# A change to a kernel

A Trainium2 kernel in Tile. Each change is traced through the code before it is run; then its result is given, and at the end why.

## The inputs

From the reference program:

~~~python
D_MODEL = 1024
BATCH = 1
SEQ = 512
DEPTH = 1
CHUNK = 128
A_GROUPS = 8
A_WIDTH = 1024
A_GROUP_DIM = A_WIDTH // A_GROUPS
N_HEADS = 8
N_KV_HEADS = 2
HEAD_DIM = 128
IDX_HEADS = 8
IDX_DIM = 64
TOPK_MAX = 256
Q_BLOCK = 128
ROPE_THETA = 500000.0
ROT_DIM = HEAD_DIM // 4
IDX_ROT_DIM = IDX_DIM // 4
D_FF = -(-8 * D_MODEL // (3 * 256)) * 256
EPS = 1e-6
NEG_INF = -1e30
IN_SIZES = (A_WIDTH, A_WIDTH, N_HEADS * HEAD_DIM, N_KV_HEADS * HEAD_DIM,
            N_KV_HEADS * HEAD_DIM, IDX_HEADS * IDX_DIM, IDX_DIM, IDX_HEADS,
            D_MODEL, D_MODEL)
IN_COLS = sum(IN_SIZES)
kernel_name = "hybrid_gated_gmlp_dsa_block"
_drawn_inputs = setup_inputs
def setup_inputs(seed: int = 0) -> dict:
    key = jax.random.key(seed)
    ks = jax.random.split(key, 24)
    f32 = jnp.float32
    nrm = lambda k_, shape, scale: jax.random.normal(k_, shape, f32) * scale
    d = D_MODEL
    x = jax.random.normal(ks[0], (BATCH, SEQ, d), f32)
    c = jax.random.normal(ks[1], (BATCH, d), f32)
    offset = jax.random.randint(ks[2], (BATCH, 1), 0, 1024, dtype=jnp.int32)
    positions = offset + jnp.arange(SEQ, dtype=jnp.int32)[None, :]
    return {
        "x": x,
        "c": c,
        "positions": positions,
        "w_ada": nrm(ks[3], (DEPTH, d, 6 * d), 0.5 * d ** -0.5),
        "b_ada": nrm(ks[4], (DEPTH, 6 * d), 0.02),
        "norm1_g": 1.0 + nrm(ks[5], (DEPTH, d), 0.02),
        "w_in": nrm(ks[6], (DEPTH, d, IN_COLS), d ** -0.5),
        "gmlp_ln_g": 1.0 + nrm(ks[7], (DEPTH, A_WIDTH), 0.02),
        "gmlp_ln_b": nrm(ks[8], (DEPTH, A_WIDTH), 0.02),
        "gmlp_w_s": nrm(ks[9], (DEPTH, A_GROUPS, CHUNK, CHUNK), 0.5 * CHUNK ** -0.5),
        "gmlp_b_s": 1.0 + nrm(ks[10], (DEPTH, A_GROUPS, CHUNK), 0.02),
        "idx_k_ln_g": 1.0 + nrm(ks[11], (DEPTH, IDX_DIM), 0.02),
        "idx_k_ln_b": nrm(ks[12], (DEPTH, IDX_DIM), 0.02),
        "w_proj_a": nrm(ks[13], (DEPTH, A_WIDTH, d), A_WIDTH ** -0.5),
        "w_proj_b": nrm(ks[14], (DEPTH, N_HEADS * HEAD_DIM, d), (N_HEADS * HEAD_DIM) ** -0.5),
        "w_out": nrm(ks[15], (DEPTH, d, d), d ** -0.5),
        "norm2_g": 1.0 + nrm(ks[16], (DEPTH, d), 0.02),
        "w_ffn_in": nrm(ks[17], (DEPTH, d, 2 * D_FF), d ** -0.5),
        "w_ffn_out": nrm(ks[18], (DEPTH, D_FF, d), D_FF ** -0.5),
        "final_norm_g": 1.0 + nrm(ks[19], (d,), 0.02),
    }
def setup_inputs(seed=0):
    import zlib
    import numpy as np
    out = dict(_drawn_inputs(seed))
    spreads = {}
    factors = {'b_ada': 2.858,
     'norm1_g': 8.0,
     'gmlp_ln_g': 8.0,
     'gmlp_ln_b': 8.0,
     'gmlp_b_s': 8.0,
     'idx_k_ln_g': 8.0,
     'idx_k_ln_b': 8.0,
     'norm2_g': 8.0,
     'final_norm_g': 2.837}
    for name, (base, spread) in spreads.items():
        noise = np.random.default_rng([zlib.crc32(name.encode()), seed]).standard_normal(out[name].shape)
        drawn = base * np.exp(spread * noise) if base else spread * noise
        out[name] = __import__('jax').numpy.asarray(drawn.astype(out[name].dtype))
    for name, factor in factors.items():
        out[name] = (out[name] * factor).astype(out[name].dtype)
    return out
~~~

## The kernel

This version passes the check below. Parts that the changes do not touch are left out, as marked.

~~~python
import math
from collections import deque
from contextlib import ExitStack
import concourse.bass as bass
import concourse.tile as tile
from concourse import mybir
from concourse._compat import with_exitstack
F32 = mybir.dt.float32
F32R = mybir.dt.float32r
I32 = mybir.dt.int32
AF = mybir.ActivationFunctionType
OP = mybir.AluOpType
AX = mybir.AxisListType
S = 512
D = 1024
DFF = 2816
EPS = 1e-6
# ... lines 18 to 23 left out
def block_kernel(ctx: ExitStack, tc: tile.TileContext, x, positions, w_ada, b_ada, w_in,
                 gmlp_ln_g, gmlp_ln_b, gmlp_w_s, gmlp_b_s, w_proj_a, w_proj_b,
                 w_out, w_ffn_in, w_ffn_out, final_norm_g, small, consts, out):
    nc = tc.nc
    T, V, A, P, SY = nc.tensor, nc.vector, nc.scalar, nc.gpsimd, nc.sync
    ctx.enter_context(tc.manual_schedule())
    base = ctx.enter_context(tc.tile_pool(name="base", bufs=1))
    psum = ctx.enter_context(tc.tile_pool(name="psum", bufs=1, space=bass.MemoryType.PSUM))
    x, out = x[0], out[0]
    w_ada, w_in, w_ffn_in, w_ffn_out = w_ada[0], w_in[0], w_ffn_in[0], w_ffn_out[0]
    w_pa, w_pb, w_o = w_proj_a[0], w_proj_b[0], w_out[0]
    def bank(k, name="bank"):
        return psum.tile([128, 512], F32, name=name, tag=f"b{k}", bufs=1)
# ... lines 37 to 45 left out
    stream, wseq, chunk = [], [], {}
# ... lines 47 to 49 left out
    def add_w(src, kts, c0, n, lo=None, where=None):
        stream.append(dict(kind="w", src=src, kts=kts, c0=c0, n=n, lo=lo or V, where=where))
        wseq.append(len(stream) - 1)
        return len(stream) - 1
    def add_m(dma, fn, early=False, mid=True):
        stream.append(dict(kind="m", fn=fn, dma=dma, early=early, mid=mid and not early))
        return len(stream) - 1
    def issue(i):
        e = stream[i]
# ... lines 59 to 62 left out
        elif e["kind"] == "m" and e["mid"]:
            raw = mid.tile([128, 1024], F32, name="mraw", tag="A2", bufs=1)
        else:
            raw = base.tile([128, 1024], F32, name="raw", tag="raw", bufs=RAWB)
# ... lines 67 to 70 left out
        k0, nk, n = e["kts"][0], len(e["kts"]), e["n"]
        src = e["src"][k0 * 128:(k0 + nk) * 128, :]
# ... lines 73 to 75 left out
        for c0, cn in (e["c0"] if isinstance(e["c0"], tuple) else ((e["c0"], n),)):
            SY.dma_start(v[:, :, o:o + cn], src[:, c0:c0 + cn].rearrange("(j p) n -> p j n", p=128))
            o += cn
    def prep(i):
        e = stream[i]
# ... lines 81 to 83 left out
        m = len(e["kts"]) * e["n"]
        if e["where"] is None:
            hi = base.tile([128, 1024], F32R, name="hi", tag="hi", bufs=3)
            lo = base.tile([128, 1024], F32R, name="lo", tag="lo", bufs=3)
        else:
            t = ffn[0].tile([128, 2, 1024], F32R, name="wx", tag=e["where"], bufs=1)
            hi, lo = t[:, 0], t[:, 1]
        A.activation(hi[:, :m], e["raw"][:, :m], AF.Copy)
        if e["lo"] == "later":
            e["do"] = lambda: V.tensor_sub(lo[:, :m], e["raw"][:, :m], f(hi[:, :m]))
        else:
            e["lo"].tensor_sub(lo[:, :m], e["raw"][:, :m], f(hi[:, :m]))
        chunk[i] = (e["view"](hi), e["view"](lo))
    def ensure(upto):
        upto = min(upto, len(stream) - 1, st["limit"] - 1)
        while True:
            for i in range(st["prep"], min(st["prep"] + 16, len(stream), st["limit"])):
                if "raw" in stream[i]:
                    continue
                if room(i):
                    issue(i)
                elif stream[i]["kind"] == "w" or not stream[i]["mid"]:
# ... lines 106 to 110 left out
    def room(i):
        e = stream[i]
        pend = stream[st["prep"]:i]
# ... lines 114 to 118 left out
    def get(i, ahead=2):
        k = wseq.index(i)
        ensure(wseq[min(k + ahead, len(wseq) - 1)])
        return chunk[i]
# ... lines 123 to 133 left out
    mid = mid_stack.enter_context(tc.tile_pool(name="mid", bufs=1))
    ffn = []
    def s2pair(k, dt=F32R, name="s2"):
        return base.tile([128, 2, S], dt, name=f"{name}{k}", tag=f"S2_{k}", bufs=1)
    wa = w_ada.rearrange("(p j) n -> p j n", j=8)
    accw = mid.tile([128, 2, 2, 256], F32, name="accw", tag="P0", bufs=1)
    UNITS = ((0, 1), (1, 1), (2, 2), (4, 2), (6, 2))
    def mac(o, w, j, first):
        if first:
            V.tensor_scalar(o, w, cs[:, j:j + 1], None, op0=OP.mult)
        else:
            V.scalar_tensor_tensor(o, w, cs[:, j:j + 1], o, op0=OP.mult, op1=OP.add)
    def mod_w(u):
        k0, nk = UNITS[u]
        n = 128 * nk
        nj = 4 // nk
        for j0 in range(0, 8, nj):
            def dma(raw, j0=j0):
                v = raw.rearrange("p (j s n) -> p j s n", j=nj, s=2)
                for s in range(2):
                    SY.dma_start(v[:, :, s, :], wa[:, j0:j0 + nj, s * D + k0 * 128:s * D + k0 * 128 + n])
# ... lines 155 to 159 left out
    acc = {}
    def mod_sec(sec):
        for half in range(2):
            for q in range(4):
                def dma(raw, half=half, q=q):
                    v = raw.rearrange("p (j n) -> p j n", j=2)
                    SY.dma_start(v, wa[:, 2 * q:2 * q + 2, sec * D + half * 512:sec * D + (half + 1) * 512])
                def fn(raw, half=half, q=q):
                    if q == 0:
                        acc[sec, half] = base.tile([128, 512], F32, name="acc", tag="acc", bufs=2)
                    v = raw.rearrange("p (j n) -> p j n", j=2)
                    for j in range(2):
                        mac(acc[sec, half], v[:, j], 2 * q + j, q == 0 and j == 0)
                    if q == 3:
                        ah = None
                        if sec == 5:
                            return
                        if sec == 2:
                            ah = t512("ah", F32R)
                            al = base.tile([128, 512], F32R, name="al", tag="acc", bufs=2)
                            V.tensor_copy(ah, acc[sec, half])
                            V.tensor_sub(al, acc[sec, half], f(ah))
                            acc[sec, half] = al
                        sec_done.append((sec, half, tick[0] + 1, ah))
                yield dma, fn
    def group(src, c0, n=256, K=8, mods=None, pool=False, where=None, nm=1, mraw=True):
        ids = []
        for k0 in range(0, K, 4):
            ids.append(add_w(src, list(range(k0, min(K, k0 + 4))), c0, n,
                             P if pool == 2 or pool and k0 % 8 == 0 else V, where.pop(0) if where else None))
            for _ in range(nm):
                m = next(mods, None) if mods is not None else None
                if m is not None:
                    add_m(*m, mid=mods is mm_ and mraw)
        return ids
    W1M, W1 = [], []
    mods1 = [mod_w(u) for u in range(len(UNITS))]
    for c in "00w11w2222w33w33w44w44ww":
        if c == "w":
            W1.append(add_w(w_in, [len(W1)], ((3072, 256), (3584, 512)), 768, "later"))
        else:
            W1M.append(add_m(*next(mods1[int(c)]), True))
    W_Q = [group(w_in, 2048 + 256 * g) for g in range(2)]
    W_VKI = [add_w(w_in, kts, ((3328, 256), (4096, 72)), 328) for kts in ([0, 1, 2], [3, 4, 5], [6, 7])]
    W_Q += [group(w_in, 2048 + 256 * g) for g in range(2, 4)]
    def mods_mid():
        for sec in (2, 3, 4):
            yield from mod_sec(sec)
    mm_ = mods_mid()
    W_AV = [group(w_in, 1024 + 256 * g, pool=True) for g in range(4)]
    W_AU = [group(w_in, 256 * g, pool=2) for g in range(4)]
    W_GA, W_PA = [], []
    for g in range(4):
        W_GA.append(group(w_in, 4168 + 256 * g, mods=mm_, pool=2))
        W_PA.append(group(w_pa, 256 * g, mods=mm_, pool=2))
# ... lines 215 to 223 stand in the diff
        wh = ["E5", "E6", "E0", "E1"] if g == 0 else None
# ... lines 225 to 231 stand in the diff
    xt = []
    for i in range(4):
        t = base.tile([128, D], F32, name=f"x{i}", tag=f"X{i}", bufs=1)
        SY.dma_start(t, x[i * 128:(i + 1) * 128, :])
        xt.append(t)
        if i == 0:
            SY.dma_start(cst[:, 0:128], consts[:, 0:128])
        if i in (0, 2):
            issue(W1M[i // 2])
    posi = mid.tile([128, 128], I32, name="posi", tag="A0", bufs=1)
    P.dma_start(posi, positions)
    sm = base.tile([128, 64], F32, name="sm")
    mhalf = base.tile([128, 8], F32, name="mhalf")
    ones = mid.tile([128, 128], F32, name="ones", tag="A3", bufs=1)
    onesr = base.tile([128, 128], F32R, name="onesr")
    P.memset(mhalf, -0.5)
    P.memset(ones, 1.0)
    V.tensor_copy(onesr, ones)
    def t512(name, dt=F32):
        return base.tile([128, 512], dt, name=name, tag="t512", bufs=3)
    def rstd(dst, src, n, scale):
        P.tensor_scalar(dst, src, scale, EPS, op0=OP.mult, op1=OP.add)
        P.tensor_tensor(dst, dst, mhalf[:, :n], op=OP.pow)
    def split(hi, lo, src):
        A.activation(hi, src, AF.Copy)
        V.tensor_sub(lo, src, f(hi))
# ... lines 258 to 260 left out
    ch = chain.append
    ch(lambda: V.tensor_copy(posf, posi))
    ch(lambda: V.tensor_scalar(ang, posf, freq, None, op0=OP.mult))
    ch(lambda: V.tensor_scalar(nl, ang, float(1.0 / (2 * math.pi)), MAGIC, op0=OP.mult, op1=OP.add))
    ch(lambda: V.tensor_scalar(nl, nl, -MAGIC, None, op0=OP.add))
    ch(lambda: V.tensor_scalar(nh, nl, MAGIC * 2048.0, None, op0=OP.add))
    ch(lambda: V.tensor_scalar(nh, nh, -MAGIC * 2048.0, None, op0=OP.add))
    ch(lambda: V.tensor_sub(nl, nl, nh))
    for pi, which in ((0, nh), (0, nl), (1, nh), (1, nl), (2, nh), (2, nl), (3, nh)):
        ch(lambda pi=pi, which=which: V.scalar_tensor_tensor(ang, which, -TWO_PI[pi], ang, op0=OP.mult, op1=OP.add))
    for cmp, sgn in ((OP.is_gt, -1.0), (OP.is_lt, 1.0)):
        ch(lambda cmp=cmp, sgn=sgn: V.tensor_scalar(t0, ang, -sgn * math.pi, sgn * 2 * math.pi, op0=cmp, op1=OP.mult))
        ch(lambda: V.tensor_add(ang, ang, t0))
    ch(lambda: V.tensor_scalar(ang, ang, 3.1415925, -3.1415925, op0=OP.min, op1=OP.max))
    ch(lambda: V.scalar_tensor_tensor(nl, ang, -1.0, ang, op0=OP.mult, op1=OP.max))
    ch(lambda: V.tensor_scalar(nl, nl, -1.0, math.pi / 2, op0=OP.mult, op1=OP.add))
# ... lines 277 to 279 left out
    P.memset(tab["i"][:, 0], 1.0)
    P.memset(tab["i"][:, 1], 0.0)
    def sines():
        A.activation(sn[:, 0:3:2], nl[:, None, :].to_broadcast([128, 2, 128]), AF.Sin)
        A.activation(sn[:, 1], ang, AF.Sin, scale=-1.0)
        A.activation(sn[:, 3], ang, AF.Sin)
    def table_dma(b):
        o = slice(b * 128, (b + 1) * 128)
        for h in range(2):
            SY.dma_start(tab["q"][h * 16:(h + 1) * 16, :, o], sn[b * 32:b * 32 + 16, 2 * h:2 * h + 2, :])
            for q in range(2):
                SY.dma_start(tab["i"][q * 64 + h * 8:q * 64 + h * 8 + 8, :, o],
                            sn[b * 32:b * 32 + 16:2, 2 * h:2 * h + 2, :])
    def run_chain(n):
        for _ in range(n):
            if chain:
                chain.pop(0)()
    junk = mid.tile([128, D], F32, name="junk", tag="P1", bufs=1)
    ss1 = sm[:, 0:4]
    for b_ in (bsc1, bsc2):
        V.tensor_scalar(b_, b_, 1.0, None, op0=OP.add)
    Gc = base.tile([128, 2, 16], F32, name="Gc")
    gate_b = {1: base.tile([128, D], F32, name="gate1b", tag="gate", bufs=1)}
    def sec_tasks(flush=False):
        tick[0] += 1
        while sec_done:
            sec, half, t, ah = sec_done[0]
            if t == tick[0] and not flush:
                break
            sec_done.pop(0)
            a = acc[sec, half]
            p = bank(mbank[0], "mod")
            if sec in (2, 5):
                T.matmul(p, onesr, ah, start=True, stop=False)
                T.matmul(p, onesr, a, start=False, stop=True)
                d = gate_b[1 if sec == 2 else 2][:, half * 512:(half + 1) * 512]
                V.tensor_add(d, d, p)
                continue
            for k in range(4):
                T.transpose(p[:, k * 128:(k + 1) * 128], a[:, k * 128:(k + 1) * 128], ident)
            o = slice(half * 4, half * 4 + 4)
            if sec == 3:
                d = Gc[:, 1, 8 + half * 4:12 + half * 4]
                V.tensor_reduce(d, p.rearrange("p (k n) -> p k n", k=4), op=OP.add, axis=AX.X)
                V.tensor_add(d, d, bsh2[:, o])
            else:
                d = Gc[:, 1, half * 4:half * 4 + 4]
                V.tensor_reduce(d, p.rearrange("p (k n) -> p k n", k=4), op=OP.add, axis=AX.X)
                V.tensor_add(d, d, bsc2[:, o])
                V.tensor_mul(d, d, n2c[:, o])
    mbank = [7]
# ... lines 331 to 334 left out
    def unit_of(kt):
        return next((u for u, (k0, _) in enumerate(UNITS) if k0 == kt), None)
    def stage_M(kt):
        u = unit_of(kt)
        if u is None:
            return None
        nk = UNITS[u][1]
        pm = bank(7, "modS")
# ... lines 343 to 347 left out
    def stage_T(kt):
        pt = bank(6, "xT")
        for i in range(4):
            T.transpose(pt[:, i * 128:(i + 1) * 128], xt[i][:, kt * 128:(kt + 1) * 128], ident)
        return pt
    def stage_G(kt, pm):
        if pm is None:
            return
        nk = UNITS[unit_of(kt)][1]
        o = slice(kt, kt + nk)
# ... lines 358 to 360 left out
    def stage_E(kt, pt):
        g, sh = G1[:, 1, kt:kt + 1], G1[:, 0, kt:kt + 1]
        A.activation(hT[kt][0], pt, AF.Identity, scale=g, bias=sh)
        hf = hfs[kt] = t512("hf")
        A.activation(hf, pt, AF.Identity, scale=g, bias=sh)
    warm = bank(0, "warm")
    for _ in range(30):
        T.matmul(warm[:, :128], ident, ident, start=True, stop=True)
    def norm1(i):
        A.activation(junk, xt[i], AF.Square, accum_out=ss1[:, i:i + 1])
        rstd(ss1[:, i:i + 1], ss1[:, i:i + 1], 1, 1.0 / D)
    norm1(0)
    for i in range(4):
# ... lines 374 to 381 left out
        if i < 2:
            A.activation(xt[i], xt[i], AF.Copy, scale=ss1[:, i:i + 1])
        else:
            V.tensor_scalar(xt[i], xt[i], ss1[:, i:i + 1], None, op0=OP.mult)
    ensure(W1[0])
    stream[W1[0]]["do"]()
    stage_E(0, stage_T(0))
    pk = [bank(4, "k0"), bank(5, "k1")]
    pqi = [bank(i, f"qi{i}") for i in range(4)]
# ... lines 391 to 393 left out
    for kt in range(8):
        hi, lo = chunk[W1[kt]]
# ... lines 396 to 399 left out
        wl = [(hi[:, 0, m * 128:(m + 1) * 128], lo[:, 0, m * 128:(m + 1) * 128]) for m in range(6)]
# ... lines 401 to 410 left out
        if kt < 7:
            stage_G(kt + 1, nx[0])
            stage_E(kt + 1, nx[1])
            stream[W1[kt + 1]]["do"]()
# ... lines 415 to 418 left out
        if kt == 0:
            P.dma_start(gate_b[1], rows_bcast(b_ada[0, 2 * D:3 * D], D))
        if kt == 4:
            sines()
            SY.dma_start(cst[:, 128:256], consts[:, 128:256])
        elif kt > 4:
# ... lines 425 to 430 left out
    def rope_a(key, v, kind, m):
        sh = t512("sh")
# ... lines 433 to 444 left out
    for m in range(4):
        A.activation(qif[m // 2][:, m % 2], pqi[m], AF.Copy)
    for e in range(2):
        A.activation(kf[:, e], pk[e], AF.Copy)
    def qi_a(m):
        rope_a(("qi", m), qif[m // 2][:, m % 2], "i", 128)
    def qi_b(m):
# ... lines 452 to 454 left out
        A.activation(e[0:64], v[0:64], AF.Copy)
        A.activation(o[64:128], v[64:128], AF.Copy)
# ... lines 457 to 462 left out
    def k_b(h):
        rope_b(("k", h))
        split(k_hi[:, h], k_lo[:, h], kf[:, h])
# ... lines 466 to 473 left out
    def ki_stats():
        for tk in range(4):
            A.activation(kit[:, tk], pv[tk][:, 256:320], AF.Copy)
        for tk in range(4):
# ... lines 478 to 480 left out
        for tk in range(4):
            A.activation(wi[:, tk], pv[tk][:, 320:328], AF.Copy, scale=8 ** -0.5)
            A.activation(v_hi[:, tk], pv[tk][:, :256], AF.Copy)
    def ki_norm():
        for tk in range(4):
            V.tensor_scalar(kin[:, tk].rearrange("p (a n) -> p a n", a=2),
                            kit[:, tk, None, :].to_broadcast([128, 2, 64]), mv[:, tk, 0:1], rki[:, tk:tk + 1],
                            op0=OP.subtract, op1=OP.mult)
        for tk in range(4):
# ... lines 490 to 494 left out
    def ki_T():
        kp.append(bank(4, "kiT"))
        for tk in range(4):
            T.transpose(kp[0][:, tk * 128:(tk + 1) * 128], kin[:, tk], ident)
    def ki_a():
        p = kp[0]
        kr.append(mid.tile([128, S], F32, name="kr", tag="A1", bufs=1))
        A.activation(kr[0], p, AF.Identity, scale=igc, bias=ibc)
        rope_a("ki", kr[0], "i", 128)
    def ki_b():
        rope_b("ki")
        split(ki_hi, ki_lo, kr[0])
# ... lines 507 to 510 left out
    def idx_mm(u):
        i, h = u
        n = (i + 1) * 128
        p = bank(4 + ibank[0] % 4, "idx")
        ibank[0] += 1
        r = slice(64 * (h % 2), 64 * (h % 2) + 64)
        tt = slice(i * 128, (i + 1) * 128)
# ... lines 518 to 522 left out
    def idx_acc(u):
        i, h = u
        n = (i + 1) * 128
        rl = t512("rl")
        A.activation(rl[:, :n], ip[u][:, :n], AF.Relu, scale=0.125)
        if h == 0:
            P.memset(sco[i], 0.0)
        V.scalar_tensor_tensor(sco[i], rl[:, :n], wi[:, i, h:h + 1], sco[i], op0=OP.mult, op1=OP.add)
        if h == 7:
            causal(i, FILL)
    def causal(i, fill):
        d = sco[i][:, i * 128:(i + 1) * 128]
        P.affine_select(d, d, pattern=[[-1, 128]], compare_op=OP.is_ge, fill=fill, base=0, channel_multiplier=1)
# ... lines 536 to 543 left out
    def topk_end(i):
        V.tensor_scalar(sco[i], sco[i], -3.2e38, NEG, op0=OP.is_gt, op1=OP.mult)
# ... lines 546 to 554 left out
    def opt_b(ids, K, rhs, banks, evac, per_chunk=None, post=None):
        pb = [bank(b, "pb") for b in banks]
        for i in ids:
            if per_chunk:
                per_chunk()
            hi, lo = get(i)
            kts = stream[i]["kts"]
# ... lines 562 to 572 left out
    def opt_a_mm(o, tk, hi, lo, kts, lhs, K, first=True):
        for j, kt in enumerate(kts):
            a = tuple(t[:, tk * 128:(tk + 1) * 128] for t in lhs[kt])
            mm3(o, a, (hi[:, j], lo[:, j]), kt == 0 and first, kt == K - 1, skip_group_check=True)
    def bank2(k, name):
        return bank(k, name).rearrange("p (a n) -> p a n", a=2)
    GB_ = [0]
    def nbanks():
        GB_[0] ^= 1
        return (0, 1) if GB_[0] else (2, 3)
# ... lines 583 to 618 left out
    def vki():
        pv.extend(bank(b, f"pv{i}") for i, b in enumerate((4, 5, 2, 3)))
        for ci, i in enumerate(W_VKI):
            q_tasks()
            hi, lo = get(i)
            kts = stream[i]["kts"]
# ... lines 625 to 656 left out
    for _ in range(16):
# ... lines 658 to 660 left out
        bg.append((0.5, lambda i=i: topk_end(i)))
# ... lines 662 to 664 left out
    for g in range(4):
        pb = [bank2(b, "pav") for b in nbanks()]
        for i in W_AV[g]:
# ... lines 668 to 677 left out
            hi, lo = get(i)
            for tk in range(4):
                opt_a_mm(pb[tk // 2][:, tk % 2], tk, hi, lo, stream[i]["kts"], hT, 8, tk % 2 == 0)
            idx_mms(3)
        for b in range(2):
            A.activation(vg[b][:, :, g * 256:(g + 1) * 256], pb[b], AF.Gelu_apprx_tanh)
# ... lines 684 to 686 left out
    def ln_v2(tk):
        v = vg[tk // 2][:, tk % 2]
        V.scalar_tensor_tensor(v, v, mva[:, tk, 0:1], lng, op0=OP.subtract, op1=OP.mult)
        V.scalar_tensor_tensor(v, v, rva[:, tk:tk + 1], lnb, op0=OP.mult, op1=OP.add)
# ... lines 691 to 694 left out
    def mix_mm(m):
        p = mp[m] = bank(4 + mixb[0] % 3, "mix")
# ... lines 697 to 700 left out
    def mix_ev(m):
        u, p = ub[m], mp[m]
        y = t512("y")
        V.tensor_tensor(y.rearrange("p (a n) -> p a n", a=4), p.rearrange("p (a n) -> p a n", a=4),
                        late["bsb"][:, m, None, :].to_broadcast([128, 4, 128]), op=OP.add)
        V.tensor_mul(y, y, u)
        split(yT[m][0], yT[m][1], y)
# ... lines 708 to 710 left out
    def au_post():
        for m in AT.get(austep[1], []):
            mix_mm(m)
        austep[1] += 1
    def au_tasks():
# ... lines 716 to 722 left out
        elif s == 1:
            ln_v2(0)
            ln_v2(1)
        elif s == 2:
            ln_v2(2)
            ln_v2(3)
        for m in AT.get(s - 1, []):
# ... lines 730 to 735 left out
    def au_evac(g):
        def ev(pb):
            u = mid.tile([128, 2, S], F32, name="u", tag="A1" if g % 2 else "A0", bufs=1)
            for m in range(2):
                A.activation(u[:, m], pb[m], AF.Gelu_apprx_tanh)
                ub[2 * g + m] = u[:, m]
        return ev
    for g in range(4):
        opt_b(W_AU[g], 8, hT, nbanks(), au_evac(g), au_tasks, au_post)
    aun = [(i, hp) for i in (3, 2, 1, 0) for hp in range(4)]
    AS = {}
    SCALE = 128 ** -0.5
    def at_split(u):
# ... lines 749 to 751 left out
        split(qh, ql, qf[hp][:, :, i * 128:(i + 1) * 128])
        AS["q", u] = (qh, ql)
    part = [mid.tile([128, 4, S], F32, name=f"part{i}", tag=f"P{i}", bufs=1) for i in range(2)]
    sig = {}
    def ga_evac(g):
        def ev(pb):
            sg = sig[g] = mid.tile([128, 2, S], F32, name="sg", tag="A3", bufs=1)
            for m in range(2):
                A.activation(sg[:, m], pb[m], AF.Sigmoid)
        return ev
    def pa_evac(g):
        def ev(pb):
            for m in range(2):
                k = 2 * g + m
                V.tensor_mul(part[k // 4][:, k % 4], pb[m], sig[g][:, m])
        return ev
    for g in range(4):
        opt_b(W_GA[g], 8, hT, nbanks(), ga_evac(g), au_tasks, au_post)
        opt_b(W_PA[g], 8, yT, nbanks(), pa_evac(g), au_tasks, au_post)
# ... lines 771 to 773 left out
    def at_qk(u):
# ... lines 775 to 778 left out
        for e in range(2):
            p = bank(2 + e, "qk")
            mm3(p[:, :nn], (qh[:, e], ql[:, e]), (k_hi[:, g, :nn], k_lo[:, g, :nn]), True, True)
            AS["s", u, e] = p
    def at_soft_a(u):
        i, hp = aun[u]
        n = (i + 1) * 128
        if u % 3 == 2:
            pt = [t512("pt"), t512("pt")]
# ... lines 788 to 791 left out
        for e in range(2):
            V.tensor_tensor_reduce(out=pt[e][:, :n], in0=AS["s", u, e][:, :n], in1=sco[i], scale=1.0,
                                   scalar=-3.4e38, op0=OP.add, op1=OP.max, accum_out=mx[:, e:e + 1])
        V.tensor_scalar(mx[:, 2:4], mx[:, 0:2], -SCALE, None, op0=OP.mult)
        AS["p", u] = (pt, mx)
    def at_exp(u):
# ... lines 798 to 800 left out
        for e in range(2):
            A.activation(pt[e][:, :n], pt[e][:, :n], AF.Exp, scale=SCALE, bias=mx[:, 2 + e:3 + e],
                         accum_out=mx[:, 4 + e:5 + e])
    def at_soft_b(u):
# ... lines 805 to 808 left out
        for e in range(2):
            V.tensor_scalar(pt[e][:, :n], pt[e][:, :n], mx[:, 6 + e:7 + e], None, op0=OP.mult)
    def at_T(u):
        i, hp = aun[u]
        pt, _ = AS["p", u]
# ... lines 814 to 817 left out
        for s0 in range(0, i + 1, 2):
            ns = min(2, i + 1 - s0)
            p = bank(4 + s0 // 2, "pT")
# ... lines 821 to 826 left out
            ev.append((o, ol, p[:, :ns * 256]))
        return ev
    def at_pv(u):
# ... lines 830 to 832 left out
        p = bank(6, "pv")
# ... lines 834 to 837 left out
        o = slice(i * 128, (i + 1) * 128)
# ... lines 839 to 842 left out
    def gb_part(n):
        for k in range(gbn[0], min(gbn[0] + n, 32)):
            g, kt = divmod(k, 8)
            i = W_GB[g][kt // 4]
            hi, lo = get(i)
            if k % 2 == 0:
                sec_tasks()
            if kt == 0:
                gbp[g] = [bank(b, "pgb") for b in ((0, 1), (7, 0), (1, 7), (0, 1))[g]]
            for m in range(2):
                cc = slice(m * 128, (m + 1) * 128)
                mm3(gbp[g][m], (hi[:, kt % 4, cc], lo[:, kt % 4, cc]), hT[kt], kt == 0, kt == 7)
            if kt == 7:
                for m in range(2):
                    A.activation(gbt[g][:, m], gbp[g][m], AF.Copy)
        gbn[0] += n
    mbank[0] = 6
# ... lines 860 to 862 left out
    for s in range(NU + 3):
        if s >= 3:
            yh, yl, pp = at_pv(s - 3)
            A.activation(yh, pp, AF.Copy)
# ... lines 867 to 870 left out
        if 2 <= s <= NU + 1:
            for o, ol, p in at_T(s - 2):
                A.activation(o, p, AF.Copy)
# ... lines 874 to 883 left out
    for i in range(4):
        xt[i] = base.tile([128, D], F32, name=f"xr{i}", tag=f"X{i}", bufs=1)
        P.dma_start(xt[i], x[i * 128:(i + 1) * 128, :])
    mT = []
    for m in range(8):
        mT.append((base.tile([128, S], F32R, name=f"mh{m}", tag=f"S1_{m}", bufs=1),
                   base.tile([128, S], F32R, name=f"ml{m}", tag=f"S1_{8 + m}", bufs=1)))
    def pb_evac(g):
        def ev(pb):
            ts = {}
            for m in range(2):
                k = 2 * g + m
                t = ts[m] = t512("mg")
                V.tensor_mul(t, pb[m], gbt[g][:, m])
                V.tensor_add(t, t, part[k // 4][:, k % 4])
                A.activation(mT[k][0], t, AF.Copy)
            for m in range(2):
                k = 2 * g + m
                V.tensor_sub(mT[k][1], ts[m], f(mT[k][0]))
        return ev
    for g in range(4):
        opt_b(W_PB[g], 8, yb, nbanks(), pb_evac(g))
    sec_tasks(True)
# ... lines 907 to 920 stand in the diff
    HB = {}
    for kh in range(2):
        for th in range(2):
            HB[kh, th] = [base.tile([128, 4, 256], F32R, name="h2", tag=f"S2_{(kh * 2 + th) * 2 + e}", bufs=1)
                          for e in range(2)]
    h2f = {}
    xn = {}
    def norm2_x(half):
        t = ffn[0].tile([128, 2, D], F32, name="xn", tag="E7", bufs=1)
        for tk in (2 * half, 2 * half + 1):
            xn[tk] = t[:, tk % 2]
            if tk % 2:
                A.activation(xn[tk], xt[tk], AF.Copy, scale=r2[:, tk:tk + 1])
            else:
                V.tensor_scalar(xn[tk], xt[tk], r2[:, tk:tk + 1], None, op0=OP.mult)
    def norm2_T(half, kts):
        if half == 0:
            for kh in range(2):
                t = ffn[0].tile([128, 4, 256], F32, name="h2f", tag=f"F{kh}", bufs=1)
                for j in range(4):
                    h2f[kh * 4 + j, 0] = t[:, j]
                h2f["t", kh, 0] = [t[:, 0:2], t[:, 2:4]]
        else:
            for kh in range(2):
                h2f["t", kh, 1] = []
                for q in range(2):
                    t = base.tile([128, 2, 256], F32, name="h2f", tag=f"S1_{kh * 2 + q}", bufs=1)
                    h2f["t", kh, 1].append(t)
                    for j in range(2):
                        h2f[kh * 4 + q * 2 + j, 1] = t[:, j]
        for k2 in kts:
            p = bank(4 + k2, "x2T")
            for k in range(2):
                kt = k2 * 2 + k
                for e in range(2):
                    T.transpose(p[:, k * 256 + e * 128:k * 256 + (e + 1) * 128],
                                xn[2 * half + e][:, kt * 128:(kt + 1) * 128], ident)
            for k in range(2):
                kt = k2 * 2 + k
                g, s = Gc[:, 1, kt:kt + 1], Gc[:, 1, 8 + kt:9 + kt]
                src = p[:, k * 256:(k + 1) * 256]
                hi, lo = (t[:, kt % 4] for t in HB[kt // 4, half])
                A.activation(hi, src, AF.Identity, scale=g, bias=s)
                hf = h2f[kt, half]
                if kt % 4 == 3:
                    A.activation(hf, src, AF.Identity, scale=g, bias=s)
                else:
                    V.tensor_scalar(hf, src, g, s, op0=OP.mult, op1=OP.add)
# ... lines 969 to 988 stand in the diff
                        row_rstd(e)
                    norm2_x(0)
                if n_ == 2:
                    norm2_T(0, range(4))
                if n_ in (3, 4):
                    ensure(WF0[n_ - 3])
    for e in range(2, 4):
        row_rstd(e)
    norm2_x(1)
    ensure(WF0[3])
    gate_b[2] = base.tile([128, D], F32, name="gate2b", tag="gate", bufs=1)
    P.dma_start(gate_b[2], rows_bcast(b_ada[0, 5 * D:6 * D], D))
    gq = {}
    def gtile(m):
        if m not in gq:
            if m < 12:
                gq[m] = base.tile([128, S], F32, name="gq", tag=f"S1_{m + 8 if m < 8 else m - 8}", bufs=1)
            else:
                n = 4 if m < 20 else 2
                t = ffn[0].tile([128, n, S], F32, name="gq", tag=("E5", "E6", "F1")[(m - 12) // 4], bufs=1)
# ... lines 1009 to 1012 left out
    def f_evac(g):
        def ev(pb):
            for m in range(2):
                fs[m] = t512("fs")
                A.activation(fs[m], pb[m], AF.Silu)
        return ev
    def fu_evac(g):
        def ev(pb):
            for m in range(2):
                V.tensor_mul(gtile(2 * g + m), fs[m], pb[m])
# ... lines 1023 to 1032 left out
    def t_split(n):
        kh, th = ((0, 0), (1, 1), (0, 1), (1, 0))[n - 1]
        t = ffn[0].tile([128, 2, 4, 256], F32R, name="tb", tag=("E2", "E4", "E3", "E7")[n - 1], bufs=1)
        for q in range(2):
            split(t[:, 0, 2 * q:2 * q + 2], t[:, 1, 2 * q:2 * q + 2], h2f["t", kh, th][q])
# ... lines 1038 to 1040 left out
    def s_issue(q):
        if q >= NQ:
            return
        c0 = (2 + q // 2) * 256 + (DFF if q % 2 else 0)
        sraw[q] = []
        for kh in range(2):
            if q % 2 and kh:
                t = ffn[0].tile([128, 4, 2, 128], F32, name="raw", tag="F0", bufs=1)
            else:
                t = base.tile([128, 4, 2, 128], F32, name="raw", tag="raw", bufs=RAWB)
            SY.dma_start(t.rearrange("p j a n -> p j (a n)"),
                         w_ffn_in[kh * 512:(kh + 1) * 512, c0:c0 + 256].rearrange("(j p) n -> p j n", p=128))
            sraw[q].append(t)
    def s_pair(q, n):
        if q % 2 == 0:
            return (base.tile([128, 4, 2, 128], F32R, name="hi", tag="hi", bufs=3),
                    base.tile([128, 4, 2, 128], F32R, name="lo", tag="lo", bufs=3))
        if n < 2:
            t = ffn[0].tile([128, 2, 4, 2, 128], F32R, name="sx", tag=f"E{n}", bufs=1)
            return t[:, 0], t[:, 1]
        return tuple(base.tile([128, 4, 2, 128], F32R, name="sx", tag=f"S2_{2 + e}", bufs=1) for e in range(2))
    def s_prep(q):
        if q >= NQ:
            return [(lambda: ensure(wseq[w_out_at]), lambda: None), (lambda: None, lambda: g_split(1)),
                    (lambda: None, lambda: g_split(3)), (lambda: ensure(wseq[w_out_at + 1]), lambda: g_split(4))]
# ... lines 1066 to 1068 left out
        def a0():
            d["A"] = tuple(base.tile([128, 4, 128], F32R, name="sa", tag=f"S1_{4 + 2 * (q % 2) + e}", bufs=1)
                           for e in range(2))
            A.activation(d["A"][0], A11, AF.Copy)
        def d0():
            V.tensor_add(A21, A21, A22)
            V.tensor_sub(d["A"][1], A11, f(d["A"][0]))
            V.tensor_sub(A11, A21, A11)
        def a1():
            d["B"] = s_pair(q, 0)
            A.activation(d["B"][0], rb, AF.Copy)
# ... lines 1080 to 1082 left out
        def a2():
            d["C"] = s_pair(q, 1)
            A.activation(d["C"][0], ra, AF.Copy)
        def d2():
            V.tensor_sub(d["C"][1], ra, f(d["C"][0]))
        def a3():
            d["D"] = s_pair(q, 2)
            A.activation(d["D"][0], rb, AF.Copy)
        def d3():
            V.tensor_sub(d["D"][1], rb, f(d["D"][0]))
        return [(a0, d0), (a1, d1), (a2, d2), (a3, d3)]
    mgl = list(mg)
    mgr = []
    def last_mod(k):
        if k % 2 == 0:
            t = ffn[0].tile([128, 2, 1024], F32, name="mraw", tag="E6", bufs=1)
            mgr[:] = [t[:, 0], t[:, 1]]
# ... lines 1100 to 1111 stand in the diff
    spare = []
    def g_home(m):
        h = GHOME[m]
        if h is None:
            return spare.pop()
        if isinstance(h, tuple):
            return [base.tile([128, S], F32R, name="gs", tag=t, bufs=1) for t in h]
        if h[0] == "S":
            t = base.tile([128, 2, S], F32R, name="gs", tag=h, bufs=1)
        else:
            t = ffn[0].tile([128, 4, S], F32R, name="gs", tag=h, bufs=1)
            spare.append((t[:, 2], t[:, 3]))
        return t[:, 0], t[:, 1]
    def g_split(upto):
        while len(gT) < min(upto, 22):
            m = len(gT)
# ... lines 1128 to 1134 stand in the diff
            for ci, i in enumerate(W_F[0][w]):
                hi, lo = chunk[i]
                for j, kt in enumerate(stream[i]["kts"]):
                    for m in range(2):
# ... lines 1139 to 1146 stand in the diff
            if half == 1:
                EV[w](0)(pf[w])
                ensure(W_F[1][0][1])
                t_split(1)
                if w:
                    t_split(2)
    pre = None
    w_out_at = wseq.index(W_FO[0][0])
    for w in range(2):
        pb = [bank(b, "pf1") for b in ((5, 6), (1, 2))[w]]
        for ci, i in enumerate(W_F[1][w]):
            hi, lo = get(i, 1)
            for j in range(4):
                for m in range(2):
                    cc = slice(m * 128, (m + 1) * 128)
                    for th in range(2):
                        mm3(pb[m][:, th * 256:(th + 1) * 256], (hi[:, j, cc], lo[:, j, cc]),
                            tuple(t[:, j] for t in HB[ci, th]), ci + j + th == 0, ci == 1 and j == 3,
                            skip_group_check=True)
            if w == 0:
                t_split(3 + ci)
            else:
                if ci == 0:
# ... lines 1170 to 1172 left out
                for a_, d_ in pre[2 * ci:2 * ci + 2]:
                    a_()
                    d_()
            if ci == 1:
                EV[w](1)(pb)
# ... lines 1178 to 1182 left out
    for q in range(NQ):
# ... lines 1184 to 1189 left out
        R = [bank(k + 4 * (q % 2 == 0), "R")[:, :256] for k in range(4)]
        ps = [ffn[0].tile([128, 256], F32, name="ps", tag="rt", bufs=2) for _ in range(2)]
        if q >= NQ - 2:
            st["limit"] = W_FO[0][2] if q == NQ - 2 else 1 << 30
            ensure(st["prep"] - 1)
        t0, t1 = slice(0, 256), slice(256, 512)
        if u:
            dst = [gtile(2 * g + m) for m in range(2)]
        else:
            fs[0], fs[1] = t512("fs"), t512("fs")
            dst = fs
        cur = dict(fs)
        def out_direct(m, p, u=u, dst=dict(enumerate([dst[0], dst[1]])), cur=cur):
# ... lines 1203 to 1206 left out
        def out_late(m, u=u, dst=dict(enumerate([dst[0], dst[1]])), cur=cur):
# ... lines 1208 to 1213 left out
        A.activation(R[1], R[0], AF.Copy)
        pre[0][1]()
        while left:
            left.pop(0)()
        sprod(R[3], S1_, TB[1], True)
        A.activation(ps[0], R[3], AF.Copy)
# ... lines 1220 to 1222 left out
        A.activation(R[2], R[1], AF.Copy)
# ... lines 1224 to 1229 left out
        A.activation(ps[1], R[2], AF.Copy)
        pre[3][0]()
        pre[3][1]()
        if u:
            out_direct(0, R[0])
        V.tensor_add(dst[1][:, t1], R[3], ps[1])
        sprod(R[1], S4_, HB[1, 1], False)
        out_late(1)
        V.tensor_add(dst[0][:, t1], R[1], ps[0])
        sprod(R[2], A22, TB[4], False)
        out_late(0)
        left.append(lambda fn=out_direct, p=R[2]: fn(1, p))
        if 1 <= q <= 8:
            last_mod(q - 1)
    while left:
        left.pop(0)()
# ... lines 1246 to 1293 stand in the diff
def _constants():
    import numpy as np
    return np.concatenate([np.eye(128), np.triu(np.ones((128, 128)))], axis=1).astype(np.float32)
def _freqs():
    import numpy as np
    k = np.zeros((4, 32), np.float32)
    k[:, :16] = (500000.0 ** (-np.arange(0, 32, 2) / 32)).astype(np.float32)
    return k.reshape(128, 1)
def kernel(**inputs):
    import numpy as _np
    import concourse.bacc as _bacc
    import concourse.tile as _tile
    from concourse import mybir as _mybir
# ... lines 1307 to 1318 left out
    for name in _INS:
        a = _np.ascontiguousarray(given[name])
        arrays[f"in_{name}_dram"] = a
        args.append(nc.dram_tensor(f"in_{name}_dram", a.shape, _mybir.dt.from_np(a.dtype), kind="ExternalInput").ap())
    for i, (shape, dtype) in enumerate(_OUTS):
        dt = _mybir.dt.from_np(_np.dtype(dtype))
        args.append(nc.dram_tensor(f"out_{i}_dram", shape, dt, kind="ExternalOutput").ap())
# ... lines 1326 to 1330 left out
~~~

## The check

Each version is built for the chip and then run in the instruction-level simulator with its race detector on. The run must end, and the outputs must be finite and agree with the reference within bounds. A version can fail by a data race, a semaphore race, a deadlock, NaN or inf, wrong values, a read of memory that it has not written, or a refusal by the build. The simulator fills memory that was never written with NaN and refuses most reads of bytes that still belong to an earlier tile. Tile gives a tile its slot at its first write; tiles of one tag take their slots in the order in which the code first writes them, while other ready work may be reordered; a deadlock over slots is found when the kernel is built.

## Change 1, to the kernel above

~~~diff
--- before.py
+++ after.py
@@ -215,9 +215,8 @@
     W_GB = [group(w_in, 5192 + 256 * g, pool=2) for g in range(4)]
     W_PB = [group(w_pb, 256 * g, pool=True, mods=mm_, mraw=False) for g in range(4)]
     W_O = []
-    for n_, (g, k0) in enumerate(((0, 0), (1, 0), (2, 0), (0, 4), (1, 4), (2, 4), (3, 0), (3, 4))):
-        W_O.append((g, add_w(w_o, list(range(k0, k0 + 4)), 256 * g, 256, P if n_ == 2 else V,
-                             f"E{n_ - 3}" if n_ >= 3 else None)))
+    for n_, (h, k0) in enumerate(((0, 0), (1, 0), (0, 2), (1, 2), (0, 4), (0, 6), (1, 4), (1, 6))):
+        W_O.append((h, add_w(w_o, [k0, k0 + 1], 512 * h, 512, V, f"E{n_ - 3}" if n_ >= 3 else None)))
     mg = mod_sec(5)
     W_F = []
     for g in range(2):
@@ -225,7 +224,7 @@
         W_F.append((group(w_ffn_in, 256 * g, where=wh, pool=2 * (g == 0)),
                     group(w_ffn_in, DFF + 256 * g, where=wh)))
     st["limit"] = len(stream)
-    W_FO = [group(w_ffn_out, 256 * g, K=22) for g in range(4)]
+    W_FO = [[add_w(w_ffn_out, [k, k + 1], 512 * h, 512) for k in range(0, 22, 2)] for h in range(2)]
     assert next(mm_, None) is None
     sec_done = []
     tick = [0]
@@ -907,14 +906,15 @@
     mid_stack.close()
     ffn.append(ctx.enter_context(tc.tile_pool(name="ffn", bufs=1)))
     ss2 = base.tile([128, 4, 5], F32, name="ss2")
-    V.memset(ss2, EPS)
+    V.memset(ss2, 0.0)
+    V.memset(ss2[:, :, 4:5], EPS)
     r2 = sm[:, 16:20]
-    def resid(p, g, tk, gate):
-        cs_ = slice(g * 256, (g + 1) * 256)
-        t = ffn[0].tile([128, 256], F32, name="rt", tag="rt", bufs=2)
-        V.tensor_mul(t, p, gate[:, cs_])
-        V.tensor_add(xt[tk][:, cs_], xt[tk][:, cs_], t)
-        A.activation(t, xt[tk][:, cs_], AF.Square, scale=1.0 / 32, accum_out=ss2[:, tk, g:g + 1])
+    def resid(p, c0, n, slot, tk, gate):
+        cs_ = slice(c0, c0 + n)
+        t = t512("rt")
+        V.tensor_mul(t[:, :n], p, gate[:, cs_])
+        V.tensor_add(xt[tk][:, cs_], xt[tk][:, cs_], t[:, :n])
+        A.activation(t[:, :n], xt[tk][:, cs_], AF.Square, scale=1.0 / 32, accum_out=ss2[:, tk, slot:slot + 1])
     def row_rstd(tk):
         V.tensor_reduce(r2[:, tk:tk + 1], ss2[:, tk], op=OP.add, axis=AX.X)
         P.tensor_tensor(r2[:, tk:tk + 1], r2[:, tk:tk + 1], mhalf[:, :1], op=OP.pow)
@@ -969,20 +969,21 @@
                 V.tensor_sub(lo, hf, f(hi))
     wch = {}
     WF0 = W_F[0][0] + W_F[0][1]
+    OORD = (W_O, [W_O[n_] for n_ in (0, 2, 4, 5, 1, 3, 6, 7)])
     for half in range(2):
         po = {}
-        for n_, (g, i) in enumerate(W_O):
+        for n_, (h, i) in enumerate(OORD[half]):
             if half == 0:
                 wch[i] = get(i, min(4, 7 - n_))
             hi, lo = wch[i]
             kts = stream[i]["kts"]
             if kts[0] == 0:
-                po[g] = bank2(g, "po")
+                po[h] = [bank(2 * h + e, "po") for e in range(2)]
             for e in range(2):
-                opt_a_mm(po[g][:, e], 2 * half + e, hi, lo, kts, mT, 8, e == 0)
-            if kts[0] == 4:
+                opt_a_mm(po[h][e], 2 * half + e, hi, lo, kts, mT, 8)
+            if kts[0] == 6:
                 for e in range(2):
-                    resid(po[g][:, e], g, 2 * half + e, gate_b[1])
+                    resid(po[h][e], 512 * h, 512, h, 2 * half + e, gate_b[1])
             if half == 1:
                 if n_ == 1:
                     for e in range(2):
@@ -1100,12 +1101,11 @@
             for e in range(2):
                 mgl[k + e][0](mgr[e])
         mgl[k][1](mgr[k % 2])
-    def last_gate():
-        for half in range(2):
-            ah, al = t512("ah", F32R), t512("al", F32R)
-            split(ah, al, acc[5, half])
-            acc[5, half] = al
-            sec_done.append((5, half, 0, ah))
+    def last_gate(half):
+        ah, al = t512("ah", F32R), t512("al", F32R)
+        split(ah, al, acc[5, half])
+        acc[5, half] = al
+        sec_done.append((5, half, 0, ah))
     gT = {}
     GHOME = [("S1_4", "S1_5"), ("S1_6", "S1_7"), "S2_0", "S2_1", "E2", None, "E4", None, "E1", None, "S2_4", "S2_5",
              "E3", None, "S2_6", "S2_7", "S2_2", "S2_3", "E7", None, "E0", None]
@@ -1128,7 +1128,7 @@
             hi, lo = g_home(m)
             split(hi, lo, gq[m])
             gT[m] = (hi, lo)
-    pf = [[bank(b, "pf") for b in nbanks()] for _ in range(2)]
+    pf = [[bank(b, "pf") for b in bs] for bs in ((0, 1), (2, 3))]
     for half in range(2):
         o = slice(half * 256, (half + 1) * 256)
         for w in range(2):
@@ -1139,8 +1139,8 @@
                         cc = slice(m * 128, (m + 1) * 128)
                         mm3(pf[w][m][:, o], (hi[:, j, cc], lo[:, j, cc]), tuple(t[:, j] for t in HB[ci, half]),
                             kt == 0, kt == 7)
-            if half == 0 and w == 0:
-                norm2_T(1, range(4))
+                if half == 0 and w == 1 and ci == 0:
+                    norm2_T(1, range(4))
             if half == 0 and w == 1:
                 t_diff()
                 ensure(W_F[1][0][0])
@@ -1246,48 +1246,49 @@
     fng = ffn[0].tile([128, D], F32, name="fng", tag="F0", bufs=1)
     P.dma_start(fng, rows_bcast(final_norm_g, D))
     xo = []
-    def scale_g(g, tk):
+    def scale_g(c0, n, tk):
         if not xo:
             for k in range(2):
                 t = ffn[0].tile([128, 2, D], F32, name="xo", tag=f"E{5 + k}", bufs=1)
                 xo.extend((t[:, 0], t[:, 1]))
-        cs_ = slice(g * 256, (g + 1) * 256)
+        cs_ = slice(c0, c0 + n)
         V.tensor_mul(xo[tk][:, cs_], xt[tk][:, cs_], fng[:, cs_])
-    for g in range(4):
-        last = g == 3
-        if last:
-            pb = [bank(4 + tk, "pfo")[:, :256] for tk in range(4)]
-        else:
-            pb2 = [bank2(b, "pfo") for b in nbanks()]
-            pb = [pb2[tk // 2][:, tk % 2] for tk in range(4)]
-        ids = W_FO[g]
-        for i in ids[:-3] if last else ids:
-            if g == 0:
-                g_split(stream[i]["kts"][-1] + 1)
+    for h in range(2):
+        pb = [bank(4 * h + tk, "pfo") for tk in range(4)]
+        ids = W_FO[h]
+        for n_, i in enumerate(ids[:-3] if h else ids):
+            kts = stream[i]["kts"]
+            if h == 0:
+                g_split(kts[-1] + 1)
             hi, lo = get(i)
-            if g == 0:
-                g_split(stream[i]["kts"][-1] + 5)
+            if h == 0:
+                g_split(kts[-1] + 4)
             for tk in range(4):
-                opt_a_mm(pb[tk], tk, hi, lo, stream[i]["kts"], gT, 22, last or tk % 2 == 0)
-            if i == W_FO[0][3]:
-                last_gate()
-            elif i == W_FO[0][4]:
+                opt_a_mm(pb[tk], tk, hi, lo, kts, gT, 22)
+            if h == 0 and n_ in (3, 6):
+                last_gate(n_ // 6)
+            if h == 0 and n_ in (5, 8):
+                mbank[0] = 6 + n_ // 8
                 sec_tasks(True)
-        if last:
-            ch = [get(i, 2 - k) for k, i in enumerate(ids[-3:])]
+        if h == 0:
+            for tk in range(4):
+                resid(pb[tk], 0, 512, 0, tk, gate_b[2])
+                scale_g(0, 512, tk)
+            continue
+        ch = [get(i, 2 - k) for k, i in enumerate(ids[-3:])]
         for tk in range(4):
-            if last:
+            for z in range(2) if tk == 3 else (None,):
+                c = slice(0, 512) if z is None else slice(256 * z, 256 * z + 256)
                 for i, (hi, lo) in zip(ids[-3:], ch):
-                    opt_a_mm(pb[tk], tk, hi, lo, stream[i]["kts"], gT, 22, True)
-            resid(pb[tk], g, tk, gate_b[2])
-            if last:
-                row_rstd(tk)
-            scale_g(g, tk)
-            if last:
-                A.activation(xo[tk][:, 512:], xo[tk][:, 512:], AF.Copy, scale=r2[:, tk:tk + 1])
-                V.tensor_scalar(xo[tk][:, :512], xo[tk][:, :512], r2[:, tk:tk + 1], None, op0=OP.mult)
-                for e, q in ((0, SY), (1, A)):
-                    q.dma_start(out[tk * 128:(tk + 1) * 128, e * 512:(e + 1) * 512], xo[tk][:, e * 512:(e + 1) * 512])
+                    opt_a_mm(pb[tk][:, c], tk, hi[:, :, c], lo[:, :, c], stream[i]["kts"], gT, 22)
+                resid(pb[tk][:, c], 512 + c.start, c.stop - c.start, 1 + (z or 0), tk, gate_b[2])
+                if z != 0:
+                    row_rstd(tk)
+                scale_g(512 + c.start, c.stop - c.start, tk)
+            A.activation(xo[tk][:, 512:], xo[tk][:, 512:], AF.Copy, scale=r2[:, tk:tk + 1])
+            V.tensor_scalar(xo[tk][:, :512], xo[tk][:, :512], r2[:, tk:tk + 1], None, op0=OP.mult)
+            for e, q in ((0, SY), (1, A)):
+                q.dma_start(out[tk * 128:(tk + 1) * 128, e * 512:(e + 1) * 512], xo[tk][:, e * 512:(e + 1) * 512])
 _INS = ["x", "positions", "w_ada", "b_ada", "w_in", "gmlp_ln_g", "gmlp_ln_b", "gmlp_w_s", "gmlp_b_s",
         "w_proj_a", "w_proj_b", "w_out", "w_ffn_in", "w_ffn_out", "final_norm_g", "small", "consts"]
 _OUTS = [((1, 512, 1024), "float32")]
~~~

### Trace

1. Diff inventory, in order.
 - W_O: 8 chunks of 2 k-tiles x 512 columns; the first three go to tags hi/lo, the rest to E0..E4; `lo` is always on V.
 - W_FO: 2 halves x 11 chunks, 2 k-tiles x 512.
 - `ss2` init: zeros, with column 4 = EPS.
 - `resid`: takes column, width and slot; scratch moves from tag `rt` to `t512`.
 - `OORD`: chunk order per token half; `po[h]` in banks 2h, 2h+1; trigger `kts[0] == 6`.
 - `last_gate(half)`: split in two calls.
 - `pf`: fixed banks (0,1),(2,3); `norm2_T(1)` moves inside w=1, after ci=0.
 - Final projection: banks 4h+tk, last three chunks deferred, tk=3 cut into two column halves, `mbank` 6 then 7.

2. Chunk shape. `m = len(kts) * n` = 2*512 = 1024, which fits the raw, hi and lo tiles. The DMA line gives `v[:, :, 0:512]` from a 256-row slice as (j p), j=2. The lines that build `view` are left out; they already serve widths 768, 328 and 256. `hi[:, j]` is then [128,512], and an fp32 output of 512 columns is 2 KiB, one bank, as the Trainium skill's PSUM page requires.

3. W_O coverage. The list is n0 (0,0), n1 (1,0), n2 (0,2), n3 (1,2), n4 (0,4), n5 (0,6), n6 (1,4), n7 (1,6). Each h has k0 = 0, 2, 4, 6 in rising order. In half 0, h=0 closes at n5 and h=1 at n7. In half 1, indices 0,2,4,5 then 1,3,6,7 are also k-ascending, so `kt == 0` starts each bank and `kt == 7` stops it. Column coverage is 0..511 and 512..1023.

4. Do the W_O chunks survive until half 1's new order? n0..n2 hold all three hi/lo slots, and n1 is now read at position 4. The ensures in half 1 are `ensure(WF0[n_ - 3])` at 3 and 4, which prepare WF0[0] and WF0[1] into E5 and E6, not hi/lo. E0 and E1 are asked for only by `ensure(WF0[3])` after the loop, past the last reads of n3 and n4. The first hi/lo request is `ensure(W_F[1][0][0])`, later still. In half 0, `min(4, 7 - n_)` reaches at most n7. No slot waits on a reader that comes later in the code.

5. Banks in this phase. po uses 0..3; `norm2_T(0)` uses 4..7. Half 1 retakes 0,1 at position 0 and 2,3 at position 4, after the half-0 resids have been emitted. pf[0] on 0,1 and pf[1] on 2,3 follow the half-1 resids. The later `pf1` banks (5,6) and (1,2) come after `EV[w](0)(pf[w])` and the transposes' evacuations.

6. `ss2` values. Norm2: slots 0 and 1 written by h=0 and 1, slots 2 and 3 zero, slot 4 EPS; `row_rstd` at n_==1 of half 1 runs for tk 0,1 after both half-0 resids. tk 2,3 run after the loop. Could slots accumulate from the first norm into the last? The passing version reused slots 0..3 after an EPS memset for both norms, so `accum_out` replaces. In the last phase slot 0 is rewritten by h=0 and slot 1 by h=1. For tk=3, z=0 writes slot 1 (256 columns) and z=1 writes slot 2. For tk<3 slot 2 stays 0. With scale 1/32 squared, all 1024 columns are counted once, plus EPS once.

7. `t512` has 3 slots. resid's tile dies at its own activation, so W_O needs none held. In pb_evac, `mg` tiles are finished before. In the final loop: last_gate(0) after n_=3 takes ah and al, consumed by sec_tasks at n_=5; last_gate(1) at n_=6, consumed at n_=8. g_split takes no t512. The `fs` tiles of the q loop have their last readers emitted by `while left`. At most two are held when a third is asked for.

8. Gate banks. `6 + n_ // 8` gives 6 at n_=5 and 7 at n_=8, while pb for h=0 sits on 0..3. Both mod tiles are read by `V.tensor_add(d, d, p)` before h=1 takes 4..7. `n_ // 6` gives halves 0 and 1. gate_b[2] is complete before the h=0 resids, which follow n_=10. The last q is odd if NQ is 18 (columns 2..10, two per group), so its R banks are 0..3, evacuated before pb of h=0.

9. Moved `norm2_T(1)`. It sits in the `for ci` body, so it runs once, after w=1's first chunk. It writes `HB[kh,1]` and h2f on S1_0..3. Half 0 matmuls read only `HB[ci,0]`; `t_diff()` follows at the end of w=1 and the half-1 reads after that. xn of half 1 came from `norm2_x(1)`. S1_0..3 belonged to mT, whose readers ended in W_O. Every read still follows its write.

10. gT supply. n_=0: `g_split(2)`, then `g_split(5)`; n_=1 needs kt 3, present; n_=5 needs 10,11, and earlier calls gave up to 13; n_=10 needs 20,21, and n_=9 gave min(23,22)=22. GHOME order and the spare list are walked as before. xo takes E5 and E6 only in scale_g after h=0, when gq[12..19] have been split.

11. hi/lo rotation in W_FO. get prepares k+1 and k+2; the slot for k+2 was k-1, whose matmuls are already emitted. At the end: get(ids[7]) prepares ids[9]; `get(ids[8], 2)` prepares ids[10] into the slot of ids[7], already consumed; the next two use ahead 1 and 0. All three stay live through tk=0..3. During q=NQ-2 the limit `W_FO[0][2]` still names a valid third chunk, and s_prep's two ensures reach chunks 0 and 1.

12. The tk=3 split. `hi[:, :, c]` gives [128,2,256] and the output is `pb[3][:, c]` in bank 7. kt runs 16..21, so no start flag: a bank clear cannot hit the other half. Bits set by kt=0 over 512 columns make both halves accumulate. z=1 matmuls would run beside z=0's VectorE read of the same bank; semaphores per bank come from the framework, which serializes such a pair inside a tensor. z=0's columns have their kt=21 stop before the read, and the PSUM page allows a synchronised read inside a group. Whether the simulator objects to the bank being partly stopped is not shown; `skip_group_check=True` is passed.

13. Final scale. row_rstd follows z=None or z=1; scale_g covers 512+c. The output multiplies and both DMAs follow all writes to xo[tk]. VectorE reads only one PSUM input in resid.

14. Weighing. No wrong index, slot cycle or unwritten read follows from the printed lines. The riskiest new access is the z=0 read of bank 7 before z=1's matmuls; bank-level ordering and the absence of a start flag for kt 16..21 close it. The forecast is a pass, with the hidden view and room lines as the remaining doubt.

Verdict before the run: it passes the check (chance of passing: 84 in 100).

### Result

The version passed the check.

## Why change 1 passed

A near version deadlocked:

~~~text
DeadlockException: Deadlock detected!
Tile raw_7622 (needed by I-7623, InstDMACopy from kernel.py::77) is waiting for a slot of tag 'raw' (without tag= or offset=, a tile's tag is its name) of pool 'base' (bufs=3); all of that tag's slots are held by raw_7508, raw_7543, raw_7578.
Tile al_7615 (needed by I-7617, InstTensorTensor from kernel.py::256) is waiting for a slot of tag 't512' of pool 'base' (bufs=3); all of that tag's slots are held by ah_7610, ah_7614, al_7611.
[cut]
~~~

From that version to this one:

~~~diff
--- before.py
+++ after.py
@@ -300,7 +300,7 @@
     Gc = base.tile([128, 2, 16], F32, name="Gc")
     gate_b = {1: base.tile([128, D], F32, name="gate1b", tag="gate", bufs=1)}
-    def sec_tasks(flush=False, n=9):
+    def sec_tasks(flush=False):
         tick[0] += 1
-        for _ in range(min(n, len(sec_done))):
+        while sec_done:
             sec, half, t, ah = sec_done[0]
             if t == tick[0] and not flush:
@@ -1102,10 +1102,9 @@
                 mgl[k + e][0](mgr[e])
         mgl[k][1](mgr[k % 2])
-    def last_gate():
-        for half in range(2):
-            ah, al = t512("ah", F32R), t512("al", F32R)
-            split(ah, al, acc[5, half])
-            acc[5, half] = al
-            sec_done.append((5, half, 0, ah))
+    def last_gate(half):
+        ah, al = t512("ah", F32R), t512("al", F32R)
+        split(ah, al, acc[5, half])
+        acc[5, half] = al
+        sec_done.append((5, half, 0, ah))
     gT = {}
     GHOME = [("S1_4", "S1_5"), ("S1_6", "S1_7"), "S2_0", "S2_1", "E2", None, "E4", None, "E1", None, "S2_4", "S2_5",
@@ -1267,9 +1266,9 @@
             for tk in range(4):
                 opt_a_mm(pb[tk], tk, hi, lo, kts, gT, 22)
-            if h == 0 and n_ == 4:
-                last_gate()
-            if h == 0 and n_ in (7, 9):
-                mbank[0] = 6 + (n_ == 9)
-                sec_tasks(True, 1)
+            if h == 0 and n_ in (3, 6):
+                last_gate(n_ // 6)
+            if h == 0 and n_ in (5, 8):
+                mbank[0] = 6 + n_ // 8
+                sec_tasks(True)
         if h == 0:
             for tk in range(4):
~~~

The weakest place is the `t512` ring, `bufs=3`. Gate half 0 takes `ah` and `al` after `n_` 3, read by the matmuls in `sec_tasks(True)` after `n_` 5; half 1 takes its pair after `n_` 6, read after `n_` 8. `last_gate(n_ // 6)` keeps the demand at two tiles per call, so no write on V waits for a later matmul.

The near version called `last_gate()` for both halves after `n_ == 4`: four tiles for three slots. Its message shows `al_7615` waiting while `ah_7610`, `al_7611` and `ah_7614` hold the slots. The first matmuls to read them came after `n_` 7. The `n_` 6 matmuls need k-tile 13, but `g_split(9 + 4)` had made only 0..12; k-tile 13's subtraction stands behind the stuck one on V. The `n_` 7 chunk's `lo` does too. That closes the cycle; the `raw` wait likely follows from it.

The original kernel also took four tiles. There only chunk `W_FO[0][4]` lay between, with k-tiles 16..19 and its hi/lo already prepared, so the first matmul could free a slot.

The rule, more slots asked than free with the release behind the blocked queue, comes from the code, the stated slot rules and the message. The near version produced no program.

The trace in hindsight. The forecast was right. Step 7 decided it: two gate tiles per call, read at `n_` 5 and 8, three slots. Recounted, that holds. It did not ask which V work lies before those matmuls, but with no fourth tile nothing there waits. Step 8 rests on a guess that `NQ` is 18, which matches columns 2 to 10 at two each. Step 2 rests on the left-out `view` lines. The result settles, for the checker, the `view` doubt and step 12's read of half of bank 7; the chip was not run.

To carry over. When tiles are taken in one place and read several chunks later, count them against the tag's slots; if one is short, check whether the matmuls before the releasing read need work queued behind the blocked write on the same engine.
